# A change to a kernel

A Trainium2 kernel in raw Bass. Each change is traced through the code before it is run; then its result is given, and at the end why.

## The inputs

From the reference program:

~~~python
D_MODEL = 1024
BATCH = 1
SEQ = 512
DEPTH = 2
N_CONV_LAYERS = DEPTH // 2
N_ATTN_LAYERS = DEPTH - N_CONV_LAYERS
CONV_WIDTH = 31
WINDOW_DILATIONS = ((128, 1), (512, 4), (2048, 16))
N_GROUPS = len(WINDOW_DILATIONS)
HEADS_PER_GROUP = 8
HEAD_DIM = 128
GROUP_WIDTH = HEADS_PER_GROUP * HEAD_DIM
Q_WIDTH = N_GROUPS * GROUP_WIDTH
ATTN_OUT_WIDTH = HEADS_PER_GROUP * HEAD_DIM
ATTN_BLOCK = 128
ROPE_THETA = 500000.0
ROT_DIM = HEAD_DIM // 4
NEG_INF = -1e30
N_EXPERTS = 64
TOP_K = 8
EXPERT_DIM = 256
SHARED_DIM = 256
ROUTED_SCALE = 2.5
MOE_ROWS = 128
DEEPNORM_ALPHA = (2.0 * DEPTH) ** 0.25
DEEPNORM_BETA = (8.0 * DEPTH) ** -0.25
LN_EPS = 1e-5
kernel_name = "yoco_conformer_dilated_attn_moe"
_drawn_inputs = setup_inputs
def setup_inputs(seed: int = 0) -> dict:
    key = jax.random.key(seed)
    ks = iter(jax.random.split(key, 32))
    f32 = jnp.float32
    def nrm(shape, scale):
        return jax.random.normal(next(ks), shape, f32) * scale
    D = D_MODEL
    nA, nB = N_CONV_LAYERS, N_ATTN_LAYERS
    return {
        "x": nrm((BATCH, SEQ, D), 1.0),
        "positions": jnp.broadcast_to(jnp.arange(SEQ, dtype=jnp.int32), (BATCH, SEQ)),
        "ln1_g": 1.0 + nrm((DEPTH, D), 0.02),
        "ln1_b": nrm((DEPTH, D), 0.02),
        "ln2_g": 1.0 + nrm((DEPTH, D), 0.02),
        "ln2_b": nrm((DEPTH, D), 0.02),
        "conv_w_in": nrm((nA, D, 2 * D), D ** -0.5),
        "conv_b_in": nrm((nA, 2 * D), 0.02),
        "conv_w_dw": nrm((nA, CONV_WIDTH, D), CONV_WIDTH ** -0.5),
        "conv_b_dw": nrm((nA, D), 0.02),
        "conv_ln_g": 1.0 + nrm((nA, D), 0.02),
        "conv_ln_b": nrm((nA, D), 0.02),
        "conv_w_out": nrm((nA, D, D), D ** -0.5 * DEEPNORM_BETA),
        "conv_b_out": nrm((nA, D), 0.02),
        "w_kv": nrm((D, 2 * Q_WIDTH), D ** -0.5),
        "attn_w_q": nrm((nB, D, Q_WIDTH), D ** -0.5),
        "attn_w_o": nrm((nB, ATTN_OUT_WIDTH, D), ATTN_OUT_WIDTH ** -0.5 * DEEPNORM_BETA),
        "router_w": nrm((DEPTH, D, N_EXPERTS), D ** -0.5),
        "router_bias": nrm((DEPTH, N_EXPERTS), 0.01),
        "exp_w_gate": nrm((DEPTH, N_EXPERTS, D, EXPERT_DIM), D ** -0.5),
        "exp_w_up": nrm((DEPTH, N_EXPERTS, D, EXPERT_DIM), D ** -0.5),
        "exp_w_down": nrm((DEPTH, N_EXPERTS, EXPERT_DIM, D), EXPERT_DIM ** -0.5 * DEEPNORM_BETA),
        "sh_w_gate": nrm((DEPTH, D, SHARED_DIM), D ** -0.5),
        "sh_w_up": nrm((DEPTH, D, SHARED_DIM), D ** -0.5),
        "sh_w_down": nrm((DEPTH, SHARED_DIM, D), SHARED_DIM ** -0.5 * DEEPNORM_BETA),
    }
def setup_inputs(seed=0):
    import zlib
    import numpy as np
    out = dict(_drawn_inputs(seed))
    spreads = {}
    factors = {'conv_ln_b': 2.699, 'conv_b_in': 2.946, 'conv_ln_g': 2.91}
    for name, (base, spread) in spreads.items():
        noise = np.random.default_rng([zlib.crc32(name.encode()), seed]).standard_normal(out[name].shape)
        drawn = base * np.exp(spread * noise) if base else spread * noise
        out[name] = __import__('jax').numpy.asarray(drawn.astype(out[name].dtype))
    for name, factor in factors.items():
        out[name] = (out[name] * factor).astype(out[name].dtype)
    return out
~~~

## The kernel

This version passes the check below. Parts that the changes do not touch are left out, as marked.

~~~python
from contextlib import ExitStack
import numpy as np
import concourse.bass as bass
from concourse import mybir
F32 = mybir.dt.float32
I32 = mybir.dt.int32
U32 = mybir.dt.uint32
F32R = mybir.dt.float32r
ALU = mybir.AluOpType
ACT = mybir.ActivationFunctionType
AXX = mybir.AxisListType.X
P = 128
D = 1024
KT = D // P
# ... lines 15 to 21 stand in the diff
F = 256
TOPK = 8
OVER = 32
NB = E + OVER
CH = 2048
SLOTS = 6
PIECES = 3
ALPHA = float(4.0 ** 0.25)
EPS = 1e-5
NEG = -1e30
QSCALE = float(128 ** -0.5)
# ... lines 33 to 36 left out
def build(nc, x, positions, ln1_g, ln1_b, ln2_g, ln2_b, conv_w_in, conv_b_in, conv_w_dw, conv_b_dw,
          conv_ln_g, conv_ln_b, conv_w_out, conv_b_out, w_kv, attn_w_q, attn_w_o, router_w, router_bias,
          exp_w_gate, exp_w_up, exp_w_down, sh_w_gate, sh_w_up, sh_w_down, inv_freq, out):
    xrows = nc.dram_tensor("xrows", [T, D], F32, kind="Internal").ap()
    acc = nc.dram_tensor("acc", [T + P, D], F32, kind="Internal").ap()
    etab = nc.dram_tensor("etab", [2, OVER], I32, kind="Internal").ap()
    stat_ex = nc.dram_tensor("stat_ex", [2, T, 2 * HEADS], F32, kind="Internal").ap()
    ctx = ExitStack()
    with ctx:
        def sb(name, shape, dt=F32):
            return ctx.enter_context(nc.sbuf_tensor(name, shape, dt))
        def sem(name):
            return ctx.enter_context(nc.semaphore(name))
        ident = sb("ident", [P, P])
        before = sb("before", [P, P])
        ones = sb("ones", [P, P])
        inv_d = sb("inv_d", [P, P])
# ... lines 54 to 62 left out
        cosT = sb("cosT", [32, T])
        sinT = sb("sinT", [32, T])
        vec_rows = sb("vec_rows", [40, P])
        vecT = sb("vecT", [P, 40])
        dwT = sb("dwT", [P, KT, TAPS])
# ... lines 68 to 77 left out
        eps = sb("eps", [P, 1])
# ... lines 79 to 82 left out
        scratch = sb("scratch", [P, 16])
# ... lines 84 to 104 left out
        PS = ctx.enter_context(nc.psum_tensor("PS", [P, 8, 512], F32))
# ... lines 106 to 108 left out
        X, XT, BIG, W = lay_out([("X", [NT, D], F32),
                                 ("XT", [KT, T], F32),
# ... lines 111 to 115 left out
        _, XTH, _, RAW, PH, PL, XTL = lay_out([("to_XTH", [NT, D], F32), ("XTH", [KT, T], F32R), ("to_RAW", [23552], F32),
                                               ("RAW", [PIECES, D], F32), ("PH", [PIECES, D], F32R),
                                               ("PL", [PIECES, D], F32R), ("XTL", [KT, T], F32R)])
        sb("all_layouts", [P, 2 * NT * D + 23552 + 3 * PIECES * D + KT * T])
        def big(at, *shape):
            n = int(np.prod(shape))
            ap = BIG[:, at:at + n]
            if len(shape) == 2:
                return ap.rearrange("p (a b) -> p a b", a=shape[0])
            if len(shape) == 3:
                return ap.rearrange("p (a b c) -> p a b c", a=shape[0], b=shape[1])
            return ap
        HALO = TAPS - 1
        HP = big(0, KT, HALO + T)
        Y = big(4352, KT, T)
        SG = big(8448, 2, T)
        SQ = big(9472, 2, T)
        RS = big(10496, T)
        DWR = BIG[0:TAPS, 11008:11008 + D]
        ROT = BIG[0:32, 16384:16384 + 4 * T].rearrange("p (a b) -> p a b", a=4)
# ... lines 136 to 141 stand in the diff
        QT = big(16384, 2, 2, T)
        KTT = big(18432, 2, 2, T)
        PR = big(20480, NT, 256)
        PRT = big(21504, 8, P)
        RT = BIG[0:32, 22528:22528 + 2 * T].rearrange("p (a b) -> p a b", a=2)
        SC, BI, BR, MK, GS, GT, SLM = (big(256 * i, NT, E) for i in range(7))
        EQ = BIG[:, 2048:4096].rearrange("p (n j e) -> p n j e", n=NT, j=8)
        EG = BIG[:, 4096:6144].rearrange("p (n j e) -> p n j e", n=NT, j=8)
        SLs = big(7424, 2, F)
        UPs = big(7936, 2, F)
        HSs = big(8448, 2, F)
        HTs = big(8960, 2, F)
        YS = big(9472, 2, D)
        AXB = big(11520, 2, D)
        XG = big(13568, 2, D)
        YB = big(17664, 2, D)
        PJ = BIG[:, 17664:19712].rearrange("p (s j q) -> p s j q", s=2, j=8)
        RR = BIG[:, 19712:22784].rearrange("p (s j b) -> p s j b", s=2, j=8)
        SLm = big(19712, 2, F)
        Hm = big(20224, 2, F)
        HTm = big(20736, 2, F)
        s_vec, s_posd, s_zero = sem("vec_loaded"), sem("pos_loaded"), sem("zeros_stored")
        s_xin = [sem(f"x_loaded{n}") for n in range(NT)]
# ... lines 165 to 168 left out
        s_pool = sem("pool_chain")
        s_dve = sem("dve_chain")
        s_act = sem("act_chain")
        s_vps, s_vev = sem("vectors_transposed"), sem("vectors_copied")
        s_ang, s_trig = sem("angles_ready"), sem("sines_ready")
# ... lines 174 to 181 stand in the diff
        s_xr = [sem(f"xrows_stored{i}") for i in range(2)]
        s_rt = sem("router_logits")
        s_sc = sem("router_scores")
        s_mk = sem("router_mask")
        s_pos = sem("ranks_ready")
# ... lines 187 to 295 left out
        def _(sp):
            def load_chunk(i):
                key, src, k, slot, freed = plan[i]
                if freed is not None:
                    sp.wait_ge(*freed)
                sp.dma_start(W[:, slot, :].rearrange("p (k n) -> p k n", k=k), src).then_inc(s_w[slot], 16)
# ... lines 302 to 307 left out
            def store_xrows(l):
                for n in range(NT):
                    sp.wait_ge(s_norm, 2 * NT * l + n + 1)
                    sp.dma_start(xrows[n * P:(n + 1) * P, :], X[:, n, :]).then_inc(s_xr[l], 16)
            def moe(l):
# ... lines 313 to 356 left out
                    load_down(it * 2 + 3, 1)
                load_down(n * 2 - 2, 0)
                load_down(n * 2 - 1, 1)
                for t in range(NT):
                    if t == 0:
# ... lines 362 to 375 stand in the diff
                load_chunk(i)
            sp.dma_start(BOUT, conv_b_out.broadcast_to([P, D])).then_inc(s_gb, 16)
            ln_vectors(0)
            for l in range(2):
                sp.dma_start(RW[:, l, :, :], router_w[l].rearrange("(k p) e -> p k e", p=P)).then_inc(s_rw, 16)
                sp.dma_start(RB[:, l, :], router_bias[l:l + 1, :].broadcast_to([P, E])).then_inc(s_rw, 16)
            sp.wait_ge(s_cst, 1)
            sp.dma_start(acc[T:T + P, :], XG[:, 0, :]).then_inc(s_zero, 16)
            for i in range(6, n_first):
                load_chunk(i)
# ... lines 386 to 395 left out
            for i in range(n_first, n_first + SLOTS):
                load_chunk(i)
            for i in range(n_first + SLOTS, len(plan)):
                load_chunk(i)
# ... lines 400 to 402 left out
            for n in range(NT):
                sp.wait_ge(s_norm, 3 * NT + n + 1)
                sp.dma_start(out[0, n * P:(n + 1) * P, :], X[:, n, :]).then_inc(s_out, 16)
# ... lines 406 to 408 left out
        def _(pool):
            chain = [0]
            def link(ins):
                chain[0] += 1
                ins.then_inc(s_pool, 1)
                pool.wait_ge(s_pool, chain[0])
            pool.memset(XG[:, 0, :], 0.0)
            pool.memset(ones[:, :], 1.0)
            pool.memset(inv_d[:, :], 1.0 / D)
            pool.memset(eps[:, :], EPS)
            pool.memset(HP[:, :, 0:HALO], 0.0)
            pool.iota(erow[:, :], [[1, NB]], base=0, channel_multiplier=0)
            pool.memset(ident[:, :], 0.0)
# ... lines 422 to 426 left out
            pool.iota(pcol[:, 1:2], [[0, 1]], base=T + 1, channel_multiplier=1, allow_small_or_imprecise_dtypes=True)
# ... lines 428 to 431 left out
            pool.affine_select(out=ident[:, :], in_=ident[:, :], compare_op=ALU.not_equal, fill=1.0, base=0,
# ... lines 433 to 444 left out
            pool.memset(mask_far[:, 0:P], 0.0).then_inc(s_cst, 1)
            pool.wait_ge(s_cst, 1)
            pool.wait_ge(s_ang, 1)
            for h in range(2):
                pool.affine_select(out=mask_far[:, h * P:(h + 1) * P], in_=mask_far[:, h * P:(h + 1) * P],
# ... lines 450 to 460 stand in the diff
                link(pool.memset(XG[:, 0:2, :], 0.0))
                def shared_hidden(n):
                    pool.wait_ge(s_ssl[l], 2 * n + 2)
                    if n >= 2:
                        pool.wait_ge(s_sht[l], n - 1)
                    pool.tensor_tensor(HSs[:, n % 2, :], SLs[:, n % 2, :], UPs[:, n % 2, :], ALU.mult).then_inc(s_sh[l], 1)
# ... lines 467 to 473 left out
                def some_slots(b):
                    return [pool.value_load(IDX[i:i + 1, bass.ds(b, 1)].bitcast(I32), min_val=0, max_val=T + P)
                            for i in (48, 64, 80, 96)]
                def by_size(slots, rows):
                    slot48, slot64, slot80, slot96 = slots
                    with pool.If(slot64 < T):
                        with pool.If(slot96 < T):
                            rows(P)
                        with pool.Else():
                            with pool.If(slot80 < T):
# ... lines 484 to 488 left out
                    with pool.Else():
                        with pool.If(slot48 < T):
# ... lines 491 to 494 left out
                def gather(b, s):
# ... lines 496 to 498 left out
                    pool.indirect_dma_start(XG[:, s, :], None, xrows, bass.IndirectOffsetOnAxis(IDXG[:, s:s + 1], axis=0),
                                            bounds_check=T - 1, oob_is_err=False).then_inc(s_ga[l][s], 16)
                def scatter(b, s, copies):
# ... lines 502 to 509 left out
                    def rows(r):
                        pool.indirect_dma_start(acc, bass.IndirectOffsetOnAxis(IDXS[0:r, s:s + 1], axis=0), YB[0:r, s, :],
                                                None, compute_op=ALU.add).then_inc(s_scat[l], 16)
# ... lines 513 to 532 left out
            def mix_in(l, n):
                link(pool.tensor_scalar(AXB[:, n % 2, :], X[:, n, :], ALPHA, None, ALU.mult))
                pool.wait_ge(s_sye[l], 2 * n + 2)
                pool.tensor_tensor(AXB[:, n % 2, :], AXB[:, n % 2, :], YS[:, n % 2, :], ALU.add).then_inc(s_ax[0], 1)
# ... lines 537 to 554 left out
        def _(act):
            A = nc.scalar.activation
            def xt_low(q):
                n = q % NT
                act.wait_ge(s_xps, q + 1)
                if q // NT == 2:
                    A(XTH[:, :, n * P:(n + 1) * P], PS[:, 4 + 2 * (n % 2):6 + 2 * (n % 2), :].rearrange("p a (k t) -> p (a k) t", k=4),
                      ACT.Copy).then_inc(s_xta, 1)
                    return
                b = xt_bank(q)
                A(XT[:, 0:4, n * P:(n + 1) * P], PS[:, b, :].rearrange("p (k t) -> p k t", k=4),
                  ACT.Copy).then_inc(s_xta, 1)
            def norm_round(r):
                for n in range(NT):
                    act.wait_ge(s_nvar, NT * r + n + 1)
                    A(std1[:, :], mv[:, 1:2], ACT.Sqrt, bias=eps[:, :]).then_inc(s_nstd, 1)
# ... lines 571 to 575 left out
            def moe(l):
                act.wait_ge(s_norm, 2 * NT * l + NT)
                act.wait_ge(s_rt, l + 1)
                A(SC, PS[:, 0, 0:256].rearrange("p (n e) -> p n e", n=NT), ACT.Sigmoid).then_inc(s_sc, 1)
                def shared_gate_up(n):
# ... lines 581 to 583 left out
                    A(SLs[:, n % 2, :], PS[:, 4 + n % 2, 0:F], ACT.Silu).then_inc(s_ssl[l], 1)
                    A(UPs[:, n % 2, :], PS[:, 4 + n % 2, F:2 * F], ACT.Copy).then_inc(s_ssl[l], 1)
                def shared_down(m):
# ... lines 587 to 589 left out
                    A(HTs[:, m % 2, :], PS[:, 6, 0:F], ACT.Copy).then_inc(s_she[l], 1)
                    for h in range(2):
# ... lines 592 to 594 left out
                        A(YS[:, m % 2, h * 512:(h + 1) * 512], PS[:, 7 if h == 0 else 3, :], ACT.Copy).then_inc(s_sye[l], 1)
                def rows_high(b, s):
                    act.wait_ge(s_tx[l], b + 1)
                    A(XH[:, s, :], PS[:, 0:2, :].rearrange("p a t -> p (a t)"), ACT.Copy).then_inc(s_xh[l], 1)
                def weights_high(b, s, it):
                    for c in range(2):
                        act.wait_ge(s_mw[l][3 - 3 * s + c], it * 16 + 16)
                        A(WH[:, s, c, :], W[:, 3 - 3 * s + c, :], ACT.Copy).then_inc(s_wh[l], 1)
                def silu(b, s):
                    act.wait_ge(s_gu[l], b + 1)
                    A(SLm[:, s, :], PS[:, 3 + s, 0:F], ACT.Silu).then_inc(s_sl[l], 1)
                def out_low(b, s):
# ... lines 607 to 609 left out
                    A(YB[:, s, 0:512], PS[:, 5, :], ACT.Copy).then_inc(s_ya[l], 1)
# ... lines 611 to 634 left out
                rows_high(1, 1)
                step(0, 0, 0, True)
                step(1, 1, 0, True)
                with act.Fori(1, n - 1) as it:
                    step(it * 2, 0, it, True)
# ... lines 640 to 684 stand in the diff
                if j >= len(pieces):
                    return
                act.wait_ge(*piece_at[j])
                if j >= PIECES:
                    act.wait_ge(*piece_used(j - PIECES))
                A(PH[:, j % PIECES, :], RAW[:, j % PIECES, :], ACT.Copy).then_inc(s_ph, 1)
# ... lines 691 to 693 left out
            for j in range(n_v):
                if j >= 1:
                    piece_high(j + PIECES - 1)
                if j % 4 == 3:
                    act.wait_ge(s_v, j + 1)
                    c = j // 4
                    for n in (0, 2):
                        A(V[:, c // 2, n, (c % 2) * 512:(c % 2 + 1) * 512], PS[:, 4 * (c % 2) + n, :], ACT.Copy).then_inc(s_ve, 1)
            def qk_copy(i, g, par, item, after):
                for w, dst in enumerate((QT, KTT)):
# ... lines 704 to 706 left out
                    if g == 0:
                        A(o, PS[:, w, :], ACT.Copy).then_inc(s_qke, 1)
                    else:
                        A(o.rearrange("p (j i) -> p j i", j=NT), PS[:, w, :].rearrange("p (i j) -> p j i", j=NT),
                          ACT.Copy).then_inc(s_qke, 1)
                    after(2 * item + w)
            def softmax(u):
# ... lines 714 to 719 left out
                for n in range(NT):
                    A(PR[:, n, :], PS[:, b + n // 2, (n % 2) * 256:(n % 2) * 256 + 256], ACT.Exp, scale=QSCALE,
                      bias=st[:, n, m:m + 1], accum_out=st[:, n, z:z + 1]).then_inc(s_p, 1)
            def probs_T(u):
                act.wait_ge(s_pt, u + 1)
                A(PRT[:, 0:4, :], PS[:, 4, :].rearrange("p (k t) -> p k t", k=4), ACT.Copy).then_inc(s_pte, 1)
                A(PRT[:, 4:8, :], PS[:, 5, :].rearrange("p (k t) -> p k t", k=4), ACT.Copy).then_inc(s_pte, 1)
            def mix_exp(hf):
                for d in range(2):
                    act.wait_ge(s_dve_w, MIX * hf + 2 * d + 2)
                    for k in range(2):
                        w = wt[:, d, k, :, 4 * hf:4 * hf + 4]
                        A(w, w, ACT.Exp).then_inc(s_wexp, 1)
            def near_weigh(hf, n):
                act.wait_ge(s_dve_w, MIX * hf + 5)
                for h in range(4 * hf, 4 * hf + 4):
                    o = O0[:, n, h * P:(h + 1) * P]
                    last = A(o, o, ACT.Copy, scale=wt[:, 0, 3, n, h:h + 1])
                last.then_inc(s_wn, 1)
            def near_T(hf, n):
                act.wait_ge(s_ot, 8 * hf + n + 1)
                bank = 7 if hf == 0 else 6 + n % 2
                A(OT4[:, hf, :, n * P:(n + 1) * P], PS[:, bank, :].rearrange("p (h t) -> p h t", h=4),
                  ACT.Copy).then_inc(s_otn, 1)
# ... lines 744 to 774 left out
        def _(dve):
            v = nc.vector
            chain = [0]
            def link(ins):
                chain[0] += 1
                ins.then_inc(s_dve, 1)
                dve.wait_ge(s_dve, chain[0])
            def xt_high(q):
                n = q % NT
                if q // NT == 2:
                    dve.wait_ge(s_xta, q + 1)
                    cols = slice(n * P, (n + 1) * P)
                    v.tensor_tensor(XTL[:, :, cols],
                                    PS[:, 4 + 2 * (n % 2):6 + 2 * (n % 2), :].rearrange("p a (k t) -> p (a k) t", k=4),
                                    XTH[:, :, cols].bitcast(F32), ALU.subtract).then_inc(s_xtv, 1)
# ... lines 790 to 793 left out
            def norm_round(r):
                dve.wait_ge(s_gb, 16 + 32 * (r + 1))
                for n in range(NT):
# ... lines 797 to 805 left out
                    else:
                        dve.wait_ge(s_xin[n], 16 * (r // 2 + 2))
# ... lines 808 to 814 left out
                    v.scalar_tensor_tensor(X[:, n, :], X[:, n, :], rstd1[:, :], LNB[:, :], ALU.mult, ALU.add).then_inc(s_norm, 1)
# ... lines 816 to 819 left out
            def route(l):
# ... lines 821 to 844 left out
                v.tensor_scalar(cntB[:, :], ones[0:E, :], cnt[:, 3:4], None, ALU.mult).then_inc(s_cb, 1)
# ... lines 846 to 871 left out
                for n in range(NT):
# ... lines 873 to 882 left out
                    v.tensor_scalar(RR[:, s, :, 0:NB], RR[:, s, :, 0:NB], pcol[:, 2 + n:3 + n], None,
                                    ALU.mult).then_inc(s_pj[l], 1)
# ... lines 885 to 896 left out
                v.tensor_scalar(IDX[:, :], tabf[:, :], -1.0, None, ALU.add).then_inc(s_tab, 1)
            def moe(l):
# ... lines 899 to 901 left out
                def add_shared(m):
                    dve.wait_ge(s_sye[l], 2 * m + 2)
                    dve.wait_ge(s_acc[l][m % 2], 16)
                    v.scalar_tensor_tensor(AXB[:, m % 2, :], X[:, m, :], ALPHA, YS[:, m % 2, :],
                                           ALU.mult, ALU.add).then_inc(s_ax[1], 1)
                def rows_low(b, s):
                    dve.wait_ge(s_xh[l], b + 1)
                    v.tensor_tensor(XL[:, s, :], PS[:, 0:2, :].rearrange("p a t -> p (a t)"), XH[:, s, :].bitcast(F32),
                                    ALU.subtract).then_inc(s_xl[l], 1)
                def weights_low(b, s):
                    for c in range(2):
                        dve.wait_ge(s_wh[l], b * 2 + 1 + c)
                        v.tensor_tensor(WL[s][:, c, :], W[:, 3 - 3 * s + c, :], WH[:, s, c, :].bitcast(F32),
                                        ALU.subtract).then_inc(s_wl[l], 1)
                def hidden(b, s):
# ... lines 917 to 919 left out
                    v.scalar_tensor_tensor(Hm[:, s, :], SLm[:, s, :], GTAB[:, bass.ds(b, 1)], PS[:, 3 + s, F:2 * F],
                                           ALU.mult, ALU.mult).then_inc(s_hd[l], 1)
# ... lines 922 to 959 left out
            v.tensor_scalar(mask_far[:, P:256], imod[:, :], 0.0, NEG, ALU.not_equal, ALU.mult).then_inc(s_ang, 1)
            dve.wait_ge(s_posd, 32)
            link(v.tensor_copy(ROT[:, 2, :], POSI.bitcast(I32)))
            link(v.tensor_scalar(ROT[:, 2, :], ROT[:, 2, :], invf[:, :], None, ALU.mult))
            link(v.tensor_scalar(ROT[:, 3, :], ROT[:, 2, :], float(1.0 / (2.0 * np.pi)), None, ALU.mult))
            link(v.tensor_scalar(ROT[:, 3, :], ROT[:, 3, :], MAGIC, None, ALU.add))
            link(v.tensor_scalar(ROT[:, 3, :], ROT[:, 3, :], MAGIC, None, ALU.subtract))
            for c in TWO_PI:
                link(v.scalar_tensor_tensor(ROT[:, 2, :], ROT[:, 3, :], -c, ROT[:, 2, :], ALU.mult, ALU.add))
            v.tensor_scalar(ROT[:, 0, :], ROT[:, 2, :], -PI_LO, PI_LO, ALU.max, ALU.min).then_inc(s_ang, 1)
            link(v.tensor_scalar(ROT[:, 1, :], ROT[:, 2, :], float(np.pi / 2), None, ALU.add))
            link(v.tensor_scalar(ROT[:, 3, :], ROT[:, 1, :], float(np.pi), float(-2.0 * np.pi), ALU.is_gt, ALU.mult))
            link(v.tensor_tensor(ROT[:, 1, :], ROT[:, 1, :], ROT[:, 3, :], ALU.add))
            v.tensor_scalar(ROT[:, 1, :], ROT[:, 1, :], -PI_LO, PI_LO, ALU.max, ALU.min).then_inc(s_ang, 1)
            dve.wait_ge(s_cst, 1)
            dve.wait_ge(s_vev, 2)
            def glu(j):
                dve.wait_ge(s_sg, j + 1)
# ... lines 978 to 1014 stand in the diff
            link(v.tensor_scalar(sinT[:, :], sinT[:, :], sgn[:, :], None, ALU.mult))
            def piece_low(j):
                if j >= len(pieces):
                    return
                dve.wait_ge(s_ph, j + 1)
                v.tensor_tensor(PL[:, j % PIECES, :], RAW[:, j % PIECES, :], PH[:, j % PIECES, :].bitcast(F32),
                                ALU.subtract).then_inc(s_pl, 1)
# ... lines 1022 to 1032 left out
            def rotate(i, g, par, item, after):
                swap = list(range(16, 32)) + list(range(16))
                for w, dst in enumerate((QT, KTT)):
# ... lines 1036 to 1051 left out
                    link(v.tensor_tensor(r1, srcv, cs, ALU.mult))
                    link(v.tensor_tensor(r0, r0, sn, ALU.mult))
                    v.tensor_tensor(src, RT[:, 0, :], RT[:, 1, :], ALU.add).then_inc(s_rot, 1)
                    after(2 * item + w)
            def row_max(u):
# ... lines 1057 to 1060 left out
                if u < 8:
                    v.tensor_tensor(S[:, 0, :], S[:, 0, :], mask_first[:, :], ALU.add)
                    link(v.tensor_tensor(S[:, 1:4, :], S[:, 1:4, :], mask_near[:, :].unsqueeze(1).broadcast_to([P, 3, 256]),
                                         ALU.add))
                else:
                    link(v.tensor_tensor(S, S, mask_far[:, :].unsqueeze(1).broadcast_to([P, 4, 256]), ALU.add))
                link(v.tensor_reduce(mx[:, :], S, AXX, ALU.max))
                v.tensor_scalar(st[:, :, stat_cols(u % 8)[0]], mx[:, :], -QSCALE, None, ALU.mult).then_inc(s_m, 1)
# ... lines 1069 to 1075 left out
            def mix_least(hf):
                dve.wait_ge(s_si, 32 + 16 * hf)
                dve.wait_ge(s_p, 4 * (12 + 4 * hf))
                c = slice(4 * hf, 4 * hf + 4)
                for d, st in enumerate((statN, statP)):
                    link(v.tensor_tensor(wt[:, d, 2, :, c], st[:, 0, :, 8 * hf:8 * hf + 4], st[:, 1, :, 8 * hf:8 * hf + 4], ALU.min))
                    for k in range(2):
                        v.tensor_tensor(wt[:, d, k, :, c], wt[:, d, 2, :, c], st[:, k, :, 8 * hf:8 * hf + 4],
                                        ALU.subtract).then_inc(s_dve_w, 1)
            def mix_weights(hf, d):
                c = slice(4 * hf, 4 * hf + 4)
# ... lines 1087 to 1093 left out
                v.tensor_tensor(wt[:, d, 3, :, c], wt[:, d, d, :, c], wt[:, d, 2, :, c], ALU.mult).then_inc(s_dve_w, 1)
            def far_weigh(hf, n):
                dve.wait_ge(s_dve_w, MIX * hf + 6)
                o = O12[:, n, 512 * hf:512 * hf + 512].rearrange("p (h c) -> p h c", h=4)
                v.tensor_tensor(o, o, wt[:, 1, 3, n, 4 * hf:4 * hf + 4].unsqueeze(2).broadcast_to([P, 4, P]),
                                ALU.mult).then_inc(s_dve_w, 1)
            def far_T(hf, n):
# ... lines 1101 to 1105 left out
                v.tensor_tensor(dst, dst, src, ALU.add).then_inc(s_ote, 1)
# ... lines 1107 to 1141 left out
        def _(pe):
            mm = nc.tensor.matmul
            def x_T(q):
                r, n = q // NT, q % NT
                if r == 0:
                    pe.wait_ge(s_xin[n], 16)
# ... lines 1148 to 1185 left out
            def moe(l):
# ... lines 1187 to 1221 left out
                for n in range(NT):
                    last = mm(PS[0:E, 2, 0:2], MK[:, n, :], ones[:, 0:2], start=(n == 0), stop=(n == NT - 1))
# ... lines 1224 to 1226 left out
                mm(PS[:, 2, 128:128 + E], cntB[:, :], before[0:E, 0:E], start=True, stop=True)
                mm(PS[:, 2, 128 + E:130 + E], cntB[:, :], ones[0:E, 0:2], start=True, stop=True).then_inc(s_ob, 1)
# ... lines 1229 to 1231 left out
                for n in range(NT):
                    pe.wait_ge(s_pj[l], n + 1)
                    for j in range(8):
                        last = mm(PS[:, 0, 256:256 + 2 * NB], PJ[:, n % 2, j, :], RR[:, n % 2, j, :],
# ... lines 1236 to 1243 left out
                def rows_T(b, s, it):
# ... lines 1245 to 1247 left out
                    for k in range(KT):
                        last = nc.tensor.transpose(PS[:, k // 4, (k % 4) * P:(k % 4 + 1) * P],
                                                   XG[:, s, :].rearrange("p (c k) -> p k c", k=KT)[:, k, :], ident[:, :])
                    last.then_inc(s_tx[l], 1)
                def gate_up(b, s):
# ... lines 1253 to 1256 left out
                    for k in range(KT):
                        xh, xl = XH[:, s, k * P:(k + 1) * P], XL[:, s, k * P:(k + 1) * P]
                        wh, wl = WH[:, s, :, k * F:(k + 1) * F], WL[s][:, :, k * F:(k + 1) * F]
                        for i, (a, w) in enumerate(((xh, wh), (xh, wl), (xl, wh))):
                            last = mm(PS[:, 3 + s, :].rearrange("p (a b) -> p a b", a=2), a, w,
                                      start=(k == 0 and i == 0), stop=(k == KT - 1 and i == 2))
                    last.then_inc(s_gu[l], 1)
                def hidden_T(b, s):
# ... lines 1265 to 1267 left out
                    for k in range(2):
                        last = nc.tensor.transpose(PS[:, 2, k * P:(k + 1) * P], Hm[:, s, k * P:(k + 1) * P], ident[:, :])
                    last.then_inc(s_ht[l], 1)
                def down_proj(b, s, it):
# ... lines 1272 to 1277 left out
                    for h in range(2):
                        for k in range(2):
                            last = mm(PS[:, 5 + h, :], HTm[:, s, k * P:(k + 1) * P], wd[:, k, h * 512:(h + 1) * 512],
# ... lines 1281 to 1292 left out
                step(0, 0, 0, True)
                step(1, 1, 0, True)
                with pe.Fori(1, n - 1) as it:
                    step(it * 2, 0, it, True)
                    step(it * 2 + 1, 1, it, True)
# ... lines 1298 to 1314 stand in the diff
                for key, bank in (("a", j % 2), ("g", 2 + j % 2)):
                    if j % 2 == 0:
                        landed(pe, (key, m))
# ... lines 1318 to 1330 stand in the diff
                pe.wait_ge(s_z, k + 1)
                for n in range(2):
# ... lines 1333 to 1338 stand in the diff
            def v_part(j, n):
                c, q = j // 4, j % 4
                for k in (2 * q, 2 * q + 1):
                    wh, wl = (w[:, j % PIECES, (k % 2) * 512:(k % 2 + 1) * 512] for w in (PH, PL))
                    xh, xl = (a[:, k, n * P:(n + 1) * P] if c < 2 else a[:, k, :].rearrange("p (i j) -> p j i", j=NT)[:, n, :]
                              for a in (XTH, XTL))
                    for i, (a, w) in enumerate(((xh, wh), (xh, wl), (xl, wh))):
                        last = mm(PS[:, 4 * (c % 2) + n, :], a, w, start=(k == 0 and i == 0), stop=(k == KT - 1 and i == 2))
# ... lines 1347 to 1371 left out
            def heads_T(hf, far, n):
# ... lines 1373 to 1377 left out
                if hf == 0:
                    if f > NT:
                        pe.wait_ge(s_ote, f - NT)
                    elif f >= 1:
                        pe.wait_ge(s_otn, f)
                    bank = 7
                else:
# ... lines 1385 to 1387 left out
                    elif f < 2 + NT:
# ... lines 1389 to 1393 left out
                for h in range(4):
                    last = nc.tensor.transpose(PS[:, bank, h * P:(h + 1) * P],
                                               o[:, n, (4 * hf + h) * P:(4 * hf + h + 1) * P], ident[:, :])
                last.then_inc(s_ot, 1)
            def project(u):
                for m, (i, g) in enumerate(items(u)):
                    for w in range(2):
# ... lines 1401 to 1404 left out
                        for k in range(KT):
                            wh, wl = (a[:, j % PIECES, k * P:(k + 1) * P] for a in (PH, PL))
                            for t, (a, b) in enumerate(((wh, XTH), (wh, XTL), (wl, XTH))):
                                last = mm(PS[:, w, :], a, b[:, k, :], start=(k == 0 and t == 0), stop=(k == KT - 1 and t == 2))
# ... lines 1409 to 1510 left out
~~~

## The check

Each version is built for the chip and then run in the instruction-level simulator with its race detector on. The run must end, and the outputs must be finite and agree with the reference within bounds. A version can fail by a data race, a semaphore race, a deadlock, NaN or inf, wrong values, a read of memory that it has not written, or a refusal by the build. The simulator fills memory that was never written with NaN and refuses most reads of bytes that still belong to an earlier tile.

## Change 1, to the kernel above

~~~diff
--- before.py
+++ after.py
@@ -15,7 +15,8 @@
 T = 512
 NT = T // P
 TAPS = 31
-POOL_TAPS = 13
+PE_TAPS = 10
+PE_TILES = 2
 HEADS = 8
 QW = 3 * D
 E = 64
@@ -136,6 +137,14 @@
         POSI = BIG[0:32, 18432:18432 + T]
         BOUT = big(15360, D)
         TP = big(18944, 4, T)
+        DG = big(20992, PE_TILES * PE_TAPS, P)
+        NEGS = big(12032, T)
+        pool_taps = [13] * (KT - PE_TILES) + [9] * PE_TILES
+        pe_taps = [0] * (KT - PE_TILES) + [PE_TAPS] * PE_TILES
+        product0 = [sum(pool_taps[:j]) for j in range(KT + 1)]
+        def adds(i):
+            j = max(k for k in range(KT) if product0[k] <= i)
+            return i - j
         V = BIG[:, 0:12288].rearrange("p (g n c) -> p g n c", g=3, n=NT)
         O0 = big(12288, NT, D)
         O12 = big(0, NT, D)
@@ -174,8 +183,9 @@
         s_xps, s_xta, s_xtv = sem("x_transposed"), sem("xt_low_copied"), sem("xt_high_copied")
         s_ag, s_sg, s_h, s_y = sem("glu_products"), sem("glu_sigmoid"), sem("glu_out"), sem("conv_out")
         s_yp, s_tp = sem("conv_first_taps"), sem("tap_products")
-        s_mu, s_yc, s_sq, s_vm = sem("mean_ready"), sem("centred"), sem("squared"), sem("variance_steps")
+        s_mu, s_yc, s_sq, s_vm = sem("means_ready"), sem("norm_steps"), sem("squared"), sem("square_means")
         s_std, s_t, s_z = sem("conv_std"), sem("conv_normed"), sem("conv_silu")
+        s_dg = sem("tap_diagonals")
         s_mix = [sem(f"mix{i}_product") for i in range(2)]
         s_res = sem("residual_added")
         s_nvar, s_nstd, s_norm = sem("norm_variance"), sem("norm_std"), sem("norm_out")
@@ -362,14 +372,14 @@
                         sp.wait_ge(s_scat[l], n * 32)
                     sp.dma_start(X[:, t, :], acc[t * P:(t + 1) * P, :]).then_inc(s_xin[t], 16)
                 return n
+            for n in range(NT):
+                sp.dma_start(X[:, n, :], x[0, n * P:(n + 1) * P, :]).then_inc(s_xin[n], 16)
+            load_chunk(0)
             for row, (v, k) in enumerate(((conv_b_in, 16), (conv_b_dw, 8), (conv_ln_g, 8), (conv_ln_b, 8))):
                 at = (0, 16, 24, 32)[row]
                 sp.dma_start(vec_rows[at:at + k, :], v.rearrange("a (k p) -> (a k) p", p=P)).then_inc(s_vec, 16)
+            load_chunk(1)
             sp.dma_start(DWR, conv_w_dw[0]).then_inc(s_vec, 16)
-            for n in range(NT):
-                sp.dma_start(X[:, n, :], x[0, n * P:(n + 1) * P, :]).then_inc(s_xin[n], 16)
-            load_chunk(0)
-            load_chunk(1)
             sp.dma_start(POSI.bitcast(I32), positions.broadcast_to([32, T])).then_inc(s_posd, 16)
             sp.dma_start(invf[:, :], inv_freq).then_inc(s_posd, 16)
             for i in range(2, 6):
@@ -450,11 +460,11 @@
                                    compare_op=ALU.is_ge, fill=NEG, base=0, pattern=[[-1, P]],
                                    channel_multiplier=1).then_inc(s_cst, 1)
             for j in range(KT):
-                for w in range(1, POOL_TAPS):
-                    i = j * POOL_TAPS + w
+                for w in range(1, pool_taps[j]):
+                    i = product0[j] + w
                     pool.wait_ge(s_tp, i + 1)
                     pool.tensor_tensor(Y[:, j, :], Y[:, j, :], TP[:, i % 4, :], ALU.add).then_inc(s_yp, 1)
-                    pool.wait_ge(s_yp, j * (POOL_TAPS - 1) + w)
+                    pool.wait_ge(s_yp, adds(i))
             def moe(l):
                 pool.wait_ge(s_norm, 2 * NT * l + NT)
                 pool.wait_ge(s_zero, 16)
@@ -640,45 +650,64 @@
                     step(it * 2 + 1, 1, it, True)
                 step(n * 2 - 2, 0, None, False)
                 step(n * 2 - 1, 1, None, False)
-            act.wait_ge(s_vps, 1)
-            A(vecT[:, :], PS[:, 0, 0:40], ACT.Copy).then_inc(s_vev, 1)
-            A(dwT[:, :, :], PS[:, 1, 0:KT * TAPS].rearrange("p (k t) -> p k t", k=KT), ACT.Copy).then_inc(s_vev, 1)
             for n in range(NT):
                 xt_low(n)
+            act.wait_ge(s_vps, 1)
+            A(vecT[:, :], PS[:, 1, 0:40], ACT.Copy).then_inc(s_vev, 1)
+            A(dwT[:, :, :], PS[:, 3, 0:KT * TAPS].rearrange("p (k t) -> p k t", k=KT), ACT.Copy).then_inc(s_vev, 1)
             act.wait_ge(s_vev, 2)
             def sigmoid(j):
                 act.wait_ge(s_ag, j + 1)
                 if j >= 2:
                     act.wait_ge(s_h, j - 1)
                 A(SG[:, j % 2, :], PS[:, 2 + j % 2, :], ACT.Sigmoid, bias=vecT[:, 8 + j:9 + j]).then_inc(s_sg, 1)
+            def square(j):
+                act.wait_ge(s_y, j + 2)
+                if j >= 2:
+                    act.wait_ge(s_vm, j - 1)
+                A(SQ[:, j % 2, :], Y[:, j, :], ACT.Square).then_inc(s_sq, 1)
             sigmoid(0)
             for j in range(KT):
                 act.wait_ge(s_h, j + 1)
-                for w in range(POOL_TAPS):
-                    i = j * POOL_TAPS + w
+                for w in range(pool_taps[j]):
+                    i = product0[j] + w
                     tap, weight = HP[:, j, w:w + T], dwT[:, j, w:w + 1]
                     if w == 0:
                         A(Y[:, j, :], tap, ACT.Identity, scale=weight, bias=vecT[:, 16 + j:17 + j]).then_inc(s_tp, 1)
                         continue
-                    before4 = i - 4 if (i - 4) % POOL_TAPS else i - 5
-                    if before4 > 0:
-                        act.wait_ge(s_yp, before4 - before4 // POOL_TAPS)
+                    if i >= 5:
+                        act.wait_ge(s_yp, adds(i - 4))
                     A(TP[:, i % 4, :], tap, ACT.Copy, scale=weight).then_inc(s_tp, 1)
-                    if w == POOL_TAPS // 2 and j + 1 < KT:
+                    if w == pool_taps[j] // 2 and j + 1 < KT:
                         sigmoid(j + 1)
+                    if w == 3 and 1 <= j <= 4:
+                        for d in range(5 * (j - 1), 5 * j):
+                            jj, ww = KT - PE_TILES + d // PE_TAPS, pool_taps[-1] + d % PE_TAPS
+                            A(DG[:, d, :], ident[:, :], ACT.Copy, scale=dwT[:, jj, ww:ww + 1]).then_inc(s_dg, 1)
+                    if w == pool_taps[j] - 2 and j >= 2:
+                        if j == 2:
+                            square(0)
+                        square(j - 1)
+                if j == 1:
+                    act.wait_ge(s_mu, 1)
+                    A(NEGS, PS[:, 5, :], ACT.Copy, scale=-float(KT)).then_inc(s_vev, 1)
             act.wait_ge(s_ang, 3)
             A(sinT[:, :], ROT[:, 0, :], ACT.Sin).then_inc(s_trig, 1)
             A(cosT[:, :], ROT[:, 1, :], ACT.Sin).then_inc(s_trig, 1)
-            for j in range(KT):
-                act.wait_ge(s_yc, j + 1)
-                if j >= 2:
-                    act.wait_ge(s_vm, j - 1)
-                A(SQ[:, j % 2, :], Y[:, j, :], ACT.Square).then_inc(s_sq, 1)
-            act.wait_ge(s_vm, KT)
-            A(RS, PS[:, 5, :], ACT.Sqrt, bias=eps[:, :]).then_inc(s_std, 1)
-            for j in range(KT):
-                act.wait_ge(s_t, j + 1)
-                A(Y[:, j, :], Y[:, j, :], ACT.Silu, scale=vecT[:, 24 + j:25 + j], bias=vecT[:, 32 + j:33 + j]).then_inc(s_z, 1)
+            A(scratch[:, 8:9], eps[:, :], ACT.Sqrt)
+            square(KT - 1)
+            act.wait_ge(s_mu, 2)
+            act.wait_ge(s_vm, KT - 1)
+            A(SQ[:, 0, :], PS[:, 4, :], ACT.Square).then_inc(s_sq, 1)
+            for half in range(2):
+                act.wait_ge(s_yc, half + 1)
+                cols = slice(256 * half, 256 * half + 256)
+                A(RS[:, cols], RS[:, cols], ACT.Sqrt, bias=eps[:, :]).then_inc(s_std, 1)
+            for i in range(2 * KT):
+                act.wait_ge(s_t, i + 1)
+                half, j = i // KT, i % KT
+                z = Y[:, j, 256 * half:256 * half + 256]
+                A(z, z, ACT.Silu, scale=vecT[:, 24 + j:25 + j], bias=vecT[:, 32 + j:33 + j]).then_inc(s_z, 1)
             norm_round(0)
             moe(0)
             def piece_high(j):
@@ -978,37 +1007,69 @@
                 v.scalar_tensor_tensor(HP[:, j, HALO:], PS[:, j % 2, :], vecT[:, j:j + 1], SG[:, j % 2, :],
                                        ALU.add, ALU.mult).then_inc(s_h, 1)
             def join(j):
-                dve.wait_ge(s_yp, (j + 1) * (POOL_TAPS - 1))
+                dve.wait_ge(s_yp, adds(product0[j + 1] - 1))
                 link(v.tensor_tensor(Y[:, j, :], Y[:, j, :], PS[:, 6, :], ALU.add))
-                v.tensor_tensor(Y[:, j, :], Y[:, j, :], PS[:, 7, :], ALU.add).then_inc(s_y, 1)
+                last = v.tensor_tensor(Y[:, j, :], Y[:, j, :], PS[:, 7, :], ALU.add)
+                if j == 0:
+                    last.then_inc(s_y, 1)
+                    return
+                if j == 1:
+                    link(last)
+                    last = v.scalar_tensor_tensor(Y[:, j, :], PS[:, 5, :], -float(KT), Y[:, j, :], ALU.mult, ALU.add)
+                if pe_taps[j]:
+                    link(last)
+                    dve.wait_ge(s_vps, j - (KT - PE_TILES) + 2)
+                    last = v.tensor_tensor(Y[:, j, :], Y[:, j, :], PS[:, j - (KT - PE_TILES), :], ALU.add)
+                last.then_inc(s_y, 1)
             glu(0)
             for j in range(KT):
                 dve.wait_ge(s_h, j + 1)
                 if j >= 1:
-                    dve.wait_ge(s_y, j)
-                for w in range(POOL_TAPS, TAPS):
-                    to = PS[:, 6 + (w - POOL_TAPS) % 2, :]
+                    dve.wait_ge(s_y, j if j == 1 else j + 1)
+                if j >= 2:
+                    dve.wait_ge(s_vev, 3)
+                first = pool_taps[j] + pe_taps[j]
+                for w in range(first, TAPS):
+                    to = PS[:, 6 + (w - first) % 2, :]
                     tap, weight = HP[:, j, w:w + T], dwT[:, j, w:w + 1]
-                    if w >= POOL_TAPS + 2:
+                    if w >= first + 2:
                         dve.wait_ge(s_dve, chain[0] - 1)
                     chain[0] += 1
-                    if w < POOL_TAPS + 2:
+                    if w == first and j >= 2:
+                        v.scalar_tensor_tensor(to, tap, weight, NEGS, ALU.mult, ALU.add).then_inc(s_dve, 1)
+                    elif w < first + 2:
                         v.tensor_scalar(to, tap, weight, None, ALU.mult).then_inc(s_dve, 1)
                     else:
                         v.scalar_tensor_tensor(to, tap, weight, to, ALU.mult, ALU.add).then_inc(s_dve, 1)
-                    if w == POOL_TAPS + (TAPS - POOL_TAPS) * 2 // 3 and j + 1 < KT:
+                    if w == first + (TAPS - first) * 2 // 3 and j + 1 < KT:
                         glu(j + 1)
                 dve.wait_ge(s_dve, chain[0])
+                if j == 1:
+                    dve.wait_ge(s_mu, 1)
+                    v.scalar_tensor_tensor(Y[:, 0, :], PS[:, 5, :], -float(KT), Y[:, 0, :], ALU.mult, ALU.add).then_inc(s_y, 1)
                 join(j)
-            dve.wait_ge(s_y, KT)
-            dve.wait_ge(s_mu, 1)
-            for j in range(KT):
-                v.tensor_tensor(Y[:, j, :], Y[:, j, :], PS[:, 4, :], ALU.subtract).then_inc(s_yc, 1)
-            dve.wait_ge(s_std, 1)
-            link(v.reciprocal(RS, RS))
-            for j in range(KT):
-                dve.wait_ge(s_sq, KT)
-                v.tensor_tensor(Y[:, j, :], Y[:, j, :], RS, ALU.mult).then_inc(s_t, 1)
+            dve.wait_ge(s_vm, KT)
+            dve.wait_ge(s_sq, KT + 1)
+            for half in range(2):
+                cols = slice(256 * half, 256 * half + 256)
+                v.tensor_tensor(RS[:, cols], PS[:, 5, cols], SQ[:, 0, cols], ALU.subtract).then_inc(s_yc, 1)
+            def centre(half, j):
+                cols = slice(256 * half, 256 * half + 256)
+                v.tensor_tensor(Y[:, j, cols], Y[:, j, cols], PS[:, 4, cols], ALU.subtract).then_inc(s_yc, 1)
+            def spread(half, j):
+                cols = slice(256 * half, 256 * half + 256)
+                dve.wait_ge(s_yc, 2 + KT * half + j + 1)
+                v.tensor_tensor(Y[:, j, cols], Y[:, j, cols], RS[:, cols], ALU.mult).then_inc(s_t, 1)
+            for half in range(2):
+                cols = slice(256 * half, 256 * half + 256)
+                for j in range(3):
+                    centre(half, j)
+                dve.wait_ge(s_std, half + 1)
+                link(v.reciprocal(RS[:, cols], RS[:, cols]))
+                for j in range(KT):
+                    spread(half, j)
+                    if j + 3 < KT:
+                        centre(half, j + 3)
             norm_round(0)
             moe(0)
             dve.wait_ge(s_trig, 2)
@@ -1298,17 +1359,11 @@
                 step(n * 2 - 2, 0, n - 1, False)
                 step(n * 2 - 1, 1, n - 1, False)
             pe.wait_ge(s_cst, 1)
-            pe.wait_ge(s_vec, 16 * 5)
-            nc.tensor.transpose(PS[:, 0, 0:40], vec_rows[:, :], ident[0:40, 0:40])
-            for k in range(KT):
-                last = nc.tensor.transpose(PS[:, 1, k * TAPS:(k + 1) * TAPS], DWR[:, k * P:(k + 1) * P], ident[0:TAPS, 0:TAPS])
-            last.then_inc(s_vps, 1)
             for n in range(NT):
                 x_T(n)
-            pe.wait_ge(s_vev, 2)
             pe.wait_ge(s_xta, NT)
             pe.wait_ge(s_xtv, NT)
-            for j in range(KT):
+            def conv_in(j):
                 m, c = j // 2, (j % 2) * P
                 if j >= 2:
                     pe.wait_ge(s_h, j - 1)
@@ -1318,13 +1373,43 @@
                     for k in range(KT):
                         last = mm(PS[:, bank, :], chunk((key, m))[:, k, c:c + P], XT[:, k, :], start=(k == 0), stop=(k == KT - 1))
                 last.then_inc(s_ag, 1)
-            for j in range(KT):
-                pe.wait_ge(s_y, j + 1)
+            def conv_stats(j):
+                pe.wait_ge(s_y, j + 2)
                 last = mm(PS[:, 4, :], inv_d[:, :], Y[:, j, :], start=(j == 0), stop=(j == KT - 1))
-            last.then_inc(s_mu, 1)
-            for j in range(KT):
+                if j == KT - 1:
+                    last.then_inc(s_mu, 1)
+                if j == 0:
+                    pe.wait_ge(s_y, 3)
+                    pe.wait_ge(s_vev, 3)
                 pe.wait_ge(s_sq, j + 1)
                 mm(PS[:, 5, :], inv_d[:, :], SQ[:, j % 2, :], start=(j == 0), stop=(j == KT - 1)).then_inc(s_vm, 1)
+            def conv_taps(j):
+                i = j - (KT - PE_TILES)
+                pe.wait_ge(s_h, j + 1)
+                pe.wait_ge(s_dg, (i + 1) * PE_TAPS)
+                for d in range(PE_TAPS):
+                    w = pool_taps[j] + d
+                    last = mm(PS[:, i, :], DG[:, i * PE_TAPS + d, :], HP[:, j, w:w + T], start=(d == 0), stop=(d == PE_TAPS - 1))
+                last.then_inc(s_vps, 1)
+            conv_in(0)
+            pe.wait_ge(s_vec, 16 * 5)
+            nc.tensor.transpose(PS[:, 1, 0:40], vec_rows[:, :], ident[0:40, 0:40])
+            for k in range(KT):
+                last = nc.tensor.transpose(PS[:, 3, k * TAPS:(k + 1) * TAPS], DWR[:, k * P:(k + 1) * P], ident[0:TAPS, 0:TAPS])
+            last.then_inc(s_vps, 1)
+            pe.wait_ge(s_vev, 2)
+            conv_in(1)
+            conv_in(2)
+            pe.wait_ge(s_y, 1)
+            mm(PS[:, 5, :], inv_d[:, :], Y[:, 0, :], start=True, stop=True).then_inc(s_mu, 1)
+            for j in range(3, KT):
+                conv_in(j)
+                conv_stats(j - 3)
+            conv_taps(KT - 2)
+            conv_stats(KT - 3)
+            conv_taps(KT - 1)
+            conv_stats(KT - 2)
+            conv_stats(KT - 1)
             for c in range(4):
                 landed(pe, ("co", c))
             for k in range(KT):
@@ -1333,6 +1418,7 @@
                     last = out_part(0, n, (k,))
                     if k == KT - 1:
                         last.then_inc(s_mix[0], 1)
+            pe.wait_ge(s_z, 2 * KT)
             out_rest(0)
             x_T_and_router(0)
             moe(0)
~~~

### Trace

1. The hunks, in order.
 - Constants: `POOL_TAPS` is replaced by `PE_TAPS = 10` and `PE_TILES = 2`.
 - BIG views: `DG` at 20992, `NEGS` at 12032, per-tile tap lists and `adds`.
 - Semaphores: `s_dg` is new; `s_mu`, `s_yc`, `s_vm` change meaning.
 - SP: the x loads and chunks 0 and 1 move earlier.
 - Pool: tap counts vary by tile.
 - ACT: `vecT`/`dwT` come from banks 1 and 3 after `xt_low`; squares, diagonals and `NEGS` enter the tap loop; Sqrt and Silu run in halves.
 - DVE: join, shift correction, variance, halves.
 - PE: conv_in, conv_stats and conv_taps are interleaved; the transposes move; `s_z` is waited to 16.

2. Space in BIG (23552 words). `DG` is 20·128 = 2560 words, 20992 to 23552, ending exactly at the limit and starting where `TP` ends (18944+2048). `NEGS` is 12032 to 12544; `DWR` ends at 12032, and the zeroed `XG[:, 0]` begins at 13568. `AXB` and `RR` overlay them only in later phases, after the convolution. No allocation grows except one semaphore.

3. Pool and ACT product ring. `product0` = 0, 13, 26, 39, 52, 65, 78, 87, 96. `adds(i)` is i − j.
 - For i = 1, pool waits `s_tp` 2 and then `s_yp` 1. For i = 14 (tile 1, w = 1), `adds` is 13, which is 12 adds of tile 0 plus 1.
 - For i = 79 (tile 6, w = 1) it is 73 = 6·12+1; for i = 95 it is 88 = 72+16.
 - ACT reuses `TP[i % 4]` after `adds(i - 4)`. When i−4 is a w = 0 product, e.g. i = 17, `adds(13)` = 12 covers all of tile 0, including slot user 9. For i = 4 the slot has no earlier user. The ring closes.

4. First PE work. `conv_in(0)` writes banks 0 and 2 after `s_xta` and `s_xtv` reach NT, so all x transposes are evacuated. The vector transposes then go to banks 1 and 3, free by the same waits. ACT copies them after `s_vps` 1, and `conv_in(1)`, the next writer of 1 and 3, follows `pe.wait_ge(s_vev, 2)`. `sigmoid(0)` follows ACT's own wait on 2. SP supplies five `s_vec` loads = 80, as waited.

5. `s_y` counts. Join 0 gives 1; the tile-0 correction gives 2; join 1 gives 3; join j gives j+2, ending at 9. `conv_stats(j)` and `square(j)` wait j+2: 2 for tile 0, 9 for tile 7. The DVE start of tile 2 waits 3, meaning join 1 has finished reading banks 6 and 7. The counts agree.

6. Shift. PE writes bank 5 with the partition sum of raw `Y[:, 0]` divided by 1024; times −8 that is minus its 128-channel mean. Tile 0 takes it in place after `s_mu` 1, which also says PE has read raw Y. Tile 1 takes it in `join`, tiles 2 to 7 through `NEGS` in the first bank-6 tap, guarded by `s_vev` 3. Each tile is shifted exactly once, so E[y²] − mean² is the right variance, and centring removes the common shift.

7. Could the interleaved PE order deadlock?
 - `conv_in(3)` waits `s_h` 2; then `conv_stats(0)` waits `s_sq` 1. `square(0)` stands in ACT tile 2 at w = 11, after `sigmoid(3)` at w = 6, which needs only `conv_in(3)`.
 - `conv_stats(2)` comes after `conv_in(5)` and needs `square(2)`, at ACT tile 3, w = 11. That square needs join 2, and `s_vm` 1 from `conv_stats(0)`.
 - At the end, `conv_taps(6)` follows `conv_stats(4)`, whose square is in ACT tile 5. `square(6)` in ACT tile 7 at w = 7 needs join 6, which needs `s_vps` 2 from `conv_taps(6)`; already issuable. `conv_taps(7)` waits `s_h` 8, whose sigmoid is ACT tile 6, w = 4. `square(7)` needs `s_vm` 6 from `conv_stats(5)`, issued before it.
 No cycle.

8. Diagonals. ACT tiles 1 to 4 make five each, d = 0 to 19, using taps 9 to 18 of tiles 6 and 7. PE waits 10 and 20. DVE starts at w = 19 for those tiles, pool covers 0 to 8: 31 taps in all. `conv_taps(6)` writes bank 0 after `s_h` 7, so `glu(6)` has read it; tile 7 uses bank 1 after `s_h` 8. `HP` slices run to 18+512 = 530, below 542. `ident` reaches ACT through PE's `s_cst` wait and `s_xps`.

9. Bank 5 among engines. `conv_stats(0)` restarts it only after `s_y` 3 and `s_vev` 3, past all three readers. Are the readers ordered with each other? ACT reads with `A(NEGS, PS[:, 5, :], ...)` after `s_mu` 1; DVE reads with the tile-0 and tile-1 corrections after the same value. No wait lies between ACT's read and those two. The Trainium skill's PSUM page says that two engines reading one bank and quadrant together also collide. It is a real hazard on the chip, but both accesses are reads, so bytes cannot differ by order. In time, ACT starts tile 1 once `glu(1)` is done, several DVE taps before DVE does, and has 13 products plus a sigmoid and five diagonals against 18 DVE taps; pool's ring can delay it to roughly four adds before pool ends. An overlap is possible, not certain.

10. Tail. ACT's `SQ[:, 0]` overwrite waits `s_vm` 7, past PE's read of `square(6)`. DVE waits `s_sq` 9 = 8 + 1 and `s_vm` 8, then subtracts one PSUM input and one SBUF input. `s_yc` is 2 after the variances; `spread(half, j)` waits 2+8·half+j+1, matching the centre order. Reciprocals follow `s_std` 1 and 2. ACT's bank-4 square ends before DVE's centring reads bank 4, by `s_sq` 9.

11. Output projection. `s_z` k+1 for k up to 7 covers tokens 0 to 255, just what n = 0, 1 need; the rest follows 16. PE may now write while DVE still reads bank 4 for half 1. The banks of `out_part` are left out, so this stays unjudged. `scratch` is likewise used in unseen lines; the source of the new write to `scratch[:, 8:9]`, `eps`, is written.

12. Weighing. Counts, ring, shift and PE order all close. The riskiest new access is the bank-5 read by ACT beside DVE's reads: no write is involved, and `pe.wait_ge(s_vev, 3)` with `s_y` 3 closes the only overwrite. The forecast is a pass, with an unordered read-read bank conflict as the chief doubt.

Verdict before the run: it passes the check (chance of passing: 60 in 100).

### Result

The version failed with a data race.

~~~text
PsumBankConflict: PSUM bank conflict (core 0): DVE READ(PS) and the earlier Activation READ(PS) both use PSUM bank 5, partitions 0-31, and nothing orders them: the earlier instruction is Activation instruction #41 and engine DVE is only synchronized with Activation instructions through #34.
Prior Instruction I-3059 : ACT Activation wait:S[means_ready]>=1 out=[dt.float32@BIG_set+12032:[[23552, 128], [1, 512]]] in=[dt.float32@PS_set+2560:[[4096, 128], [1, 512]], 0, -8, 0] func=ActivationFunctionType.Copy  update:S[vectors_copied]++1
Current Instruction I-4368 : DVE TensorScalarPtr wait:S[means_ready]>=1 out=[dt.float32@BIG_set+4352:[[23552, 128], [1, 512]]] in=[dt.float32@PS_set+2560:[[4096, 128], [1, 512]], -8, dt.float32@BIG_set+4352:[[23552, 128], [1, 512]]] op0=AluOpType.mult reverse0=False op1=AluOpType.add reverse1=False apply_transpose=False is_tensor_scalar_addr=False is_scalar_tensor_tensor=True is_tensor_tensor_scan=False negate_second_output=False  update:S[conv_out]++1
~~~

## Trying a fix

Step 9 found this pair: I-3059, Activation #41, is the `NEGS` copy, and I-4368 is DVE's tile-0 correction. Both wait only for `means_ready` 1, and DVE knows Activation through #34. A wait by DVE for `s_vev` 3 orders both of its reads.

~~~diff
--- before.py
+++ after.py
@@ -1047,4 +1047,5 @@
                 if j == 1:
                     dve.wait_ge(s_mu, 1)
+                    dve.wait_ge(s_vev, 3)
                     v.scalar_tensor_tensor(Y[:, 0, :], PS[:, 5, :], -float(KT), Y[:, 0, :], ALU.mult, ALU.add).then_inc(s_y, 1)
                 join(j)
~~~

The third `s_vev` increment completes with the `NEGS` copy, so the tile-0 correction and the tile-1 one in `join` both follow it. ACT reaches the copy through `glu(1)`, `conv_in(2)`, pool's adds and `s_mu` 1, none of which needs the correction, so no cycle arises. No count or space changes. The remaining doubt is a hidden second fault: the banks of `out_part` beside the half-1 reads of bank 4, or the use of `scratch`. Chance of passing: 82 in 100.

The patched version passed the check.

The pass confirms that ordering DVE's bank-5 reads behind the `NEGS` copy closes the conflict without a deadlock; the patched version was not run on a chip. It cures the fault and gives up the possible overlap of DVE's tile-0 correction with ACT's last tile-1 work and the copy. The `s_mu` wait beside it is now redundant. The other place to mend is before ACT's copy, with a wait for `s_y` 3, untried.

## Why change 1 failed

The rule is that two engines may not touch one PSUM bank in the same 32-partition quadrant unless one is ordered after the other, reads included. It comes from the Trainium skill's PSUM page, which reports that a ScalarE read beside a VectorE read raises `PSUM_COLLISION` and mostly returns wrong data. Before the change, DVE alone read the mean in bank 4 and ACT alone read the variance in bank 5. Whether the two reads would overlap in time on a chip was not tried.

The trace in hindsight. Step 9 found the exact pair and wrote "No wait lies between ACT's read and those two", then discounted it because "both accesses are reads" and because an overlap was only possible. The check asks for order and not for an overlap in time or a changed byte, and the PSUM page cited in that step includes reads against reads. Step 12 then called the conflict a doubt and not the finding.

Step 9's remark that "bytes cannot differ by order" is no comfort either: on that page it is the collision, not the order, that gives the readers wrong data. Step 10 has the right form for such a pair: ACT's bank-4 square is ordered before DVE's bank-4 reads by `dve.wait_ge(s_sq, KT + 1)`. The correction of tile 0 had no such wait.

The passing run of the patched version bears out the deciding steps 5 and 7: the `s_y` counts and the interleaved PE order hold, also with DVE waiting for the copy.

To carry over. When a change lets ACT and DVE both read a PSUM bank after one PE increment, look for a chain of waits, direct or through another engine, that puts one read after the other. A shared wait on the producer does not order them, and two unordered reads of one bank and quadrant conflict.
